# A change to a kernel

A Trainium2 kernel in raw Bass. Each change is traced through the code before it is run; then its result is given, and at the end why.

## The inputs

From the reference program:

~~~python
D_MODEL = 2048
BATCH = 1
SEQ = 512
DEPTH = 1
GRID_W = 64
ROPE_THETA = 10000.0
Q_BLOCK = 128
EPS = 1e-6
HEAD_DIM = 128
HA = 8
HKV = 2
G_A = HA // HKV
HB = 8
QK_NOPE = 128
QK_ROPE = 64
V_DIM = 128
KV_RANK = 512
QK_B = QK_NOPE + QK_ROPE
W_QA = HA * HEAD_DIM
W_KA = HKV * HEAD_DIM
W_VA = HKV * HEAD_DIM
W_QB = HB * QK_B
W_CKV = KV_RANK
W_KPE = QK_ROPE
W_IN = W_QA + W_KA + W_VA + W_QB + W_CKV + W_KPE
MIX_A = HA * HEAD_DIM
MIX_B = HB * V_DIM
MIX_W = MIX_A + MIX_B
D_FF = 4 * D_MODEL
N_MOD = 6
kernel_name = "hybrid_gqa_mla_axialrope_block"
_drawn_inputs = setup_inputs
def setup_inputs(seed: int = 0) -> dict:
    key = jax.random.key(seed)
    ks = jax.random.split(key, 20)
    f = jnp.float32
    def w(k, shape, fan_in):
        return jax.random.normal(k, shape, f) * (fan_in ** -0.5)
    def gain(k, shape):
        return 1.0 + 0.05 * jax.random.normal(k, shape, f)
    L = DEPTH
    return {
        "x": jax.random.normal(ks[0], (BATCH, SEQ, D_MODEL), f),
        "c": jax.random.normal(ks[1], (BATCH, D_MODEL), f),
        "w_ada": w(ks[2], (L, D_MODEL, N_MOD * D_MODEL), D_MODEL),
        "b_ada": 0.02 * jax.random.normal(ks[3], (L, N_MOD * D_MODEL), f),
        "g_pre_attn": gain(ks[4], (L, D_MODEL)),
        "w_in": w(ks[5], (L, D_MODEL, W_IN), D_MODEL),
        "g_q_a": gain(ks[6], (L, HEAD_DIM)),
        "g_k_a": gain(ks[7], (L, HEAD_DIM)),
        "g_ckv": gain(ks[8], (L, KV_RANK)),
        "w_kv_b": w(ks[9], (L, KV_RANK, HB * (QK_NOPE + V_DIM)), KV_RANK),
        "g_out_a": gain(ks[10], (L, MIX_A)),
        "g_out_b": gain(ks[11], (L, MIX_B)),
        "w_out": w(ks[12], (L, MIX_W, D_MODEL), MIX_W),
        "g_post_attn": gain(ks[13], (L, D_MODEL)),
        "g_pre_mlp": gain(ks[14], (L, D_MODEL)),
        "w_mlp_in": w(ks[15], (L, D_MODEL, D_FF), D_MODEL),
        "w_mlp_out": w(ks[16], (L, D_FF, D_MODEL), D_FF),
        "g_post_mlp": gain(ks[17], (L, D_MODEL)),
    }
def setup_inputs(seed=0):
    import zlib
    import numpy as np
    out = dict(_drawn_inputs(seed))
    spreads = {}
    factors = {'g_pre_attn': 7.518,
     'g_q_a': 8.0,
     'g_k_a': 8.0,
     'g_ckv': 3.505,
     'g_out_a': 3.224,
     'g_out_b': 3.352}
    for name, (base, spread) in spreads.items():
        noise = np.random.default_rng([zlib.crc32(name.encode()), seed]).standard_normal(out[name].shape)
        drawn = base * np.exp(spread * noise) if base else spread * noise
        out[name] = __import__('jax').numpy.asarray(drawn.astype(out[name].dtype))
    for name, factor in factors.items():
        out[name] = (out[name] * factor).astype(out[name].dtype)
    return out
~~~

## The kernel

This version passes the check below. Parts that the changes do not touch are left out, as marked.

~~~python
import math
from contextlib import ExitStack
import numpy as np
import concourse.bass as bass
from concourse import mybir
F32, F32R = mybir.dt.float32, mybir.dt.float32r
ACT, ALU, AX = mybir.ActivationFunctionType, mybir.AluOpType, mybir.AxisListType
P = 128
T = 512
NT = T // P
D = 2048
KD = D // P
COLS = 512
NB = D // COLS
QROWS = 2
RING = 4
HEADS = 8
RANK = 512
KR = RANK // P
ROPE_B = 64
D_FF = 4 * D
GROUPS = 8
FCH = D_FF // GROUPS // P
EPS = 1e-6
SCALE_A = 1.0 / math.sqrt(128)
SCALE_B = 1.0 / math.sqrt(128 + ROPE_B)
# ... lines 27 to 35 stand in the diff
def w_after(c):
    return {1: 0, 3: 1, 5: 2, 6: 3} if c < NB else {1: 0, 3: 1, 5: 2}
# ... lines 38 to 45 left out
    after = [u for u, w in w_after(c).items() if w == i][0]
# ... lines 47 to 49 left out
PROJ_RAW = phase_raw(MODS) + 3
PROJ_W = start_n(MODS, 0)
PROJ_BLOCKS = 4
def has_third(b, j):
    return b in (1, PROJ_BLOCKS) or j < 4
def proj_raw(b, j):
    return PROJ_RAW + sum(2 + has_third(c, i) for c in range(1, b + 1) for i in range(UNITS_D) if c < b or i < j)
KV_RAW = proj_raw(PROJ_BLOCKS + 1, 0)
KV_W = PROJ_W + PROJ_BLOCKS * UNITS_D
# ... lines 59 to 84 left out
class At:
    depth = RING
    def __init__(self, const, i=None, per=0):
        assert per % RING == 0
        self.const, self.i, self.per = const, i, per
    def slot(self):
        return self.const % RING
    def count(self, times=1, more=0, each=1):
# ... lines 93 to 103 stand in the diff
    def step(self, instruction):
        instruction.then_inc(self.sem, 1)
        self.n += 1
        self.engine.wait_ge(self.sem, self.loop + self.n)
    def enter(self, i, per):
        self.loop, self.at, self.per = i * per, self.n, per
# ... lines 110 to 112 left out
def build(nc, a, out, x1_dram, y_dram):
    with ExitStack() as ctx:
        sem = lambda name: ctx.enter_context(nc.semaphore(name))
        base, KB = 16512, 1024
        room = ctx.enter_context(nc.sbuf_tensor("room", [P, 53000], F32))
        def sb(name, kb, shape, dtype=F32):
            size = int(np.prod(shape)) * 4
            assert int(kb * KB) + size <= 53000 * 4, name
            return nc.alloc_sbuf_tensor_at(name, [P] + list(shape), dtype, offset=base + int(kb * KB))
# ... lines 122 to 127 left out
        ident = small("ident", [P])
        rot = small("rot", [P])
        ones = small("ones", [P])
# ... lines 131 to 138 left out
        mod_m = small("mod_m", [2 * KD])
# ... lines 140 to 151 left out
        hi = [sb(f"hi{i}", 20 + 4 * i, [QROWS, COLS], F32R) for i in range(RING)]
        lo = [sb(f"lo{i}", 36 + 4 * i, [QROWS, COLS], F32R) for i in range(RING)]
        x_tok = [sb(f"x_tok{t}", at, [D]) for t, at in enumerate((148, 156, 180, 116))]
# ... lines 155 to 161 stand in the diff
        for name, at in (("q", 100), ("qr", 178)):
            stage[name] = (sb(f"{name}_hi", at, [2, T], F32R), sb(f"{name}_lo", at + 4, [2, T], F32R))
        o_hi, o_lo = sb("o_hi", 52, [KD, T], F32R), sb("o_lo", 84, [KD, T], F32R)
        h2_hi, h2_lo = sb("h2_hi", 52, [KD, T], F32R), sb("h2_lo", 84, [KD, T], F32R)
        x_t = sb("x_t", 116, [KD, T])
        x_at = lambda k: x_t[:, KD - 1 - k, :]
# ... lines 168 to 176 stand in the diff
        x_res = sb("x_res", 148, [NT, D])
        start_acc = [sb(f"start_acc{i}", at, [COLS]) for i, at in enumerate((188, 190, 192, 202, 148, 150, 152, 154))]
        sum_at = lambda s, q: start_acc[(4 if s >= 2 else 0) + 2 * (s % 2) + q]
        q_park = sb("q_park", 156, [4, T])
        mod_acc = [sb(f"mod_acc{i}", at, [HALF]) for i, at in enumerate((180, 152, 180, 180))]
# ... lines 182 to 186 left out
        tok = sb("tok", 194, [NT, COLS])
# ... lines 188 to 190 left out
        c_hi, c_lo = sb("c_hi", 186, [KR, T], F32R), sb("c_lo", 148, [KR, T], F32R)
# ... lines 192 to 214 left out
        psum = ctx.enter_context(nc.psum_tensor("bank", [P, 8, COLS], F32))
        bank = [psum[:, i, :] for i in range(8)]
        sets = (bank[0:4], bank[4:8])
# ... lines 218 to 228 left out
        x_d = a["x"].rearrange("b (t p) d -> (b t) p d", p=P)
# ... lines 230 to 235 left out
        raw_used, hi_ready, w_used = sems("raw_used hi_ready w_used")
        dve_own, pool_own = sems("dve_own pool_own")
        x_landed = [sem(f"x_landed{i}") for i in range(NT)]
        vec_landed, const_landed, tab_landed, ones_ready = sems("vec_landed const_landed tab_landed ones_ready")
        vec_turned, vec_ready, exp_c = sems("vec_turned vec_ready exp_c")
        half_summed, heads_out, bias_added = sems("half_summed heads_out bias_added")
        x_sq, x_var, x_sqrt, x_normed, x_turned, x_t_ready = sems("x_sq x_var x_sqrt x_normed x_turned x_t_ready")
        mod_summed, mod_reduced, mod_read = sems("mod_summed mod_reduced mod_read")
        cols_ready, h_hi_ready, h_ready = sems("cols_ready h_hi_ready h_ready")
        copied, c_sq, var_ready, sqrt_ready, rstd_ready = sems("copied c_sq var_ready sqrt_ready rstd_ready")
        tok_ready, turned, turned_out = sems("tok_ready turned turned_out")
        kr_copied, kr_turned, kr_sum, kr_hi_done, kr_ready = sems("kr_copied kr_turned kr_sum kr_hi_done kr_ready")
        c_hi_done, c_ready, kg_hi_done, kg_ready = sems("c_hi_done c_ready kg_hi_done kg_ready")
        q_hi_done, k_hi_done, qk_ready, v_hi_done, v_ready = sems("q_hi_done k_hi_done qk_ready v_hi_done v_ready")
        s_done, nb_ready, exp_done, rt_ready, p_act_ready, p_dve_ready = sems("s_done nb_ready exp_done rt_ready p_act_ready p_dve_ready")
# ... lines 251 to 272 left out
        TURNS = [4, 4, 4, 2, 4]
# ... lines 274 to 279 stand in the diff
        def at_out(n, j):
            r = 3 * j if j < 4 else 2 * j + 4
            if isinstance(n, int):
                return At(OUT_RAW + OUT_RAW_N * n + r), At(OUT_W + OUT_W_N * n + j)
            return At(OUT_RAW + r, n, OUT_RAW_N), At(OUT_W + j, n, OUT_W_N)
# ... lines 285 to 293 left out
        def gate_units(g, j):
# ... lines 295 to 299 left out
            ks = [g * 2 + i // 2] + ([2 * (GROUPS - 1) + i // 2] if first else [])
# ... lines 301 to 323 left out
        def _(sp):
# ... lines 325 to 342 left out
            def start_weights(c, i):
# ... lines 344 to 351 left out
                sp.wait_ge(raw_used, at.count(1, 1 - at.depth))
                for to, width, cols in parts:
                    dst = raw[at.slot()][:].rearrange("p q n -> p (q n)")[:, to:to + 4 * width].rearrange("p (q n) -> p q n", q=4)
# ... lines 355 to 360 stand in the diff
            for i in range(3):
# ... lines 362 to 368 stand in the diff
                            sp.dma_start(raw[at.slot()][:, q, :].rearrange("p (h e) -> p h e", h=HEADS),
                                         q_b[j, :, q, :, P:P + ROPE_B]).then_inc(raw_landed[at.slot()], 16)
# ... lines 371 to 488 left out
            for t in range(NT):
                for half in range(2):
                    sp.wait_ge(out_ready, 4 * t + 2 * half + 2)
                    cols = slice(half * D // 2, (half + 1) * D // 2)
                    sp.dma_start(out_d[t][:, cols], x1_back[t][:, cols]).then_inc(out_saved, 16)
            sp.wait_ge(out_saved, 16 * 2 * NT)
        landings = [0] * START_RING
        landed_at = {}
        twice = [start_w(c, i) for c in range(NB) for i in range(3)] + [start_w(c, 2) for c in range(NB, MODS)]
# ... lines 498 to 504 stand in the diff
            if at.const < OUT_RAW:
                assert at.i is None
                value = landed_at[at.const]
            else:
                slot = at.slot()
# ... lines 510 to 514 left out
        def _(act):
            def split_hi(r, w, pairs=None):
                wait_raw(act, r)
                if w.i is not None or w.const >= RING:
                    act.wait_ge(w_used, w.count(1, 1 - RING))
                for dst, src in (pairs or [(hi[w.slot()][:], raw[r.slot()][:])]):
# ... lines 521 to 529 stand in the diff
                act.wait_ge(x_var, t + 1)
                nc.scalar.activation(stat_s[:, t, 0:1], stat_v[:, t, 0:1], ACT.Sqrt).then_inc(x_sqrt, 1)
            for t in range(NT):
                act.wait_ge(x_landed[t], 16)
# ... lines 534 to 543 left out
            def start_w_hi(c, i):
                at, w = StartAt(start_w(c, i)), At(start_n(c, i))
                flat = lambda x: x[:].rearrange("p q n -> p (q n)")
                dst, src = flat(hi[w.slot()]), flat(raw[at.slot()])
                if c < NB:
                    n = HALF if i < 3 else COLS
                    split_hi(at, w, [(dst[:, 0:n], src[:, 0:n])])
                elif i < 2:
                    split_hi(at, w)
                else:
                    dup = dst[:, 0:COLS].rearrange("p (k m e) -> p k m e", k=4, m=2)
                    one = src[:, 0:4 * ROPE_B].rearrange("p (k e) -> p k e", k=4)
                    split_hi(at, w, [(dup[:, :, m, :], one) for m in range(2)] + [(dst[:, COLS:HALF], src[:, 4 * ROPE_B:4 * ROPE_B + COLS])])
            def start_h(c):
                act.wait_ge(cols_ready, c + 1)
                if c >= NB:
                    act.wait_ge(w_used, start_n(c - NB, 3) + 1)
                for j in range(4):
                    n, k = 4 * c + j, (4 * c + j) % KD
                    if n >= 4:
                        act.wait_ge(h_ready, n - 3)
                    g, b = gsc_a[:, c % NB, j:j + 1], shf_a[:, c % NB, j:j + 1]
                    for dst in (h_f32[j][:], h_hi[:, k, :]):
                        if c < NB:
                            ins = nc.scalar.activation(dst, x_at(k), ACT.Copy, scale=g)
                        else:
                            ins = nc.scalar.activation(dst, x_at(k), ACT.Identity, scale=g, bias=b)
                    ins.then_inc(h_hi_ready, 1)
# ... lines 572 to 580 stand in the diff
            for c in range(1, NB):
# ... lines 582 to 594 left out
            for c in range(NB + 1, MODS):
                start_w_hi(c, 0)
                start_h(c)
# ... lines 598 to 604 stand in the diff
                    act.dma_start(rot[:], a["rot"]).then_inc(tab_landed, 16)
                    act.dma_start(tab_t[:], a["tab_t"]).then_inc(tab_landed, 16)
                    act.dma_start(tab_a[:], a["tab_a"]).then_inc(tab_landed, 16)
# ... lines 608 to 619 stand in the diff
                elif b <= 4:
                    for t in range(NT):
                        nc.scalar.activation(tok[:, t, :], s[t][:], ACT.Copy).then_inc(copied, 1)
                elif b <= 6:
                    for n in range(4):
                        nc.scalar.activation(k_nope[:, 4 * (b - 5) + n, :], s[n][:], ACT.Copy).then_inc(copied, 1)
                else:
                    for t in range(NT):
                        dst = v_lat[:, t, 4 * (b - 7):4 * (b - 7) + 4, :].rearrange("p h e -> p (h e)")
                        nc.scalar.activation(dst, s[t][:], ACT.Copy).then_inc(copied, 1)
            def turned_copy(b):
                for n in range(TURNS[b]):
                    act.wait_ge(turned, TURNS_SUM[b] + n + 1)
                    src = sets[b % 2][n][:]
                    if b == 0:
                        k = 3 * KD + 2 * HEADS + n
                        nc.scalar.activation(ckv[:, n, :], src, ACT.Copy, scale=gains[:, k:k + 1]).then_inc(turned_out, 1)
                    elif b == 3:
                        nc.scalar.activation(k_gqa[:, n, :], src, ACT.Copy).then_inc(turned_out, 1)
                    else:
# ... lines 640 to 646 stand in the diff
                    split_hi(*proj_at(b, j))
                    if b == 1 and j == 0:
                        act.wait_ge(w_used, PROJ_W)
                        nc.scalar.activation(tmp[0][:], bank[4][:], ACT.Copy).then_inc(kr_copied, 1)
                        nc.scalar.activation(q_o[:, HEADS + QH, :], bank[5][:], ACT.Copy, scale=SCALE_B).then_inc(heads_out, 1)
# ... lines 652 to 663 left out
                    if j == 5 and b == 1:
                        act.wait_ge(rstd_ready, 1)
                        for t in range(NT):
                            nc.scalar.activation(tok[:, t, :], sets[0][t][:], ACT.Copy, scale=rstd[:, t, 0:1]).then_inc(copied, 1)
                    if j == 7 and b == 1:
# ... lines 669 to 678 stand in the diff
                    act.wait_ge(s_done, H * 4 - 4)
                if grp:
                    act.wait_ge(bias_added, QH)
                nc.scalar.activation(flat(stage["q"][0][:, bass.ds(h & 1, 1), :]), flat(q_o[:, bass.ds(h + grp * HEADS, 1), :]), ACT.Copy).then_inc(q_hi_done, 1)
            def stage_k(h, pair=None):
                if pair is not None:
                    nc.scalar.activation(flat(stage["qr"][0][:, bass.ds(pair & 1, 1), :]), flat(q_rot[:, bass.ds(pair, 1), :]), ACT.Copy)
                nc.scalar.activation(flat(stage["k"][0][:, bass.ds(h & 1, 1), :]), flat(k_nope[:, bass.ds(h, 1), :]), ACT.Copy).then_inc(k_hi_done, 1)
            def values_hi(dst, g):
# ... lines 688 to 693 stand in the diff
                    b = 4 + (j - 3) // 2
                    act.wait_ge(w_used, KV_W if b == 4 else KV_W + 2 * (b - 4))
                    if b == 4:
                        act.wait_ge(turned, TURNS_SUM[4])
                    copy_out(b)
                if j == 6:
                    act.wait_ge(mod_read, MODS + 2)
# ... lines 701 to 703 left out
                if j == 4:
                    nc.scalar.activation(kg_hi[:], k_gqa[:], ACT.Copy).then_inc(kg_hi_done, 1)
# ... lines 706 to 710 left out
            values_hi(vg1, 1)
# ... lines 712 to 722 stand in the diff
            def stage_values(h):
                nc.scalar.activation(stage["v"][0][:].rearrange("p (c e) -> p c e", c=NT), v_lat[:, :, bass.ds(h, 1), :].rearrange("p t a e -> p t (a e)"),
                                     ACT.Copy).then_inc(v_hi_done, 1)
            def exp(t, H):
                act.wait_ge(nb_ready, H * 4 + (t + 1))
                nc.scalar.activation(prob[:, t, :], bank[t][:], ACT.Exp, bias=top[:, t:t + 1], accum_out=total[:, t:t + 1]).then_inc(exp_done, 1)
# ... lines 729 to 739 left out
            def attend(cur, nxt, after, pair=None):
# ... lines 741 to 759 left out
                if nxt:
                    exp(1, nxt[2])
                    normalise(0, nxt[2])
                    exp(2, nxt[2])
                    normalise(1, nxt[2])
# ... lines 765 to 777 stand in the diff
            attend(A(HEADS - 2), A(HEADS - 1), B(0), 0)
            attend(A(HEADS - 1), B(0), B(1))
            with act.Fori(0, HEADS // 2 - 1) as p:
# ... lines 781 to 787 stand in the diff
            act.wait_ge(s_done, 4 * 2 * HEADS)
            act.wait_ge(pt_done, 4 * 2 * HEADS)
            for k in range(KD):
                if k == KD - 1:
                    act.wait_ge(o_done, 2 * HEADS)
                nc.scalar.activation(o_hi[:, k, :], q_o[:, k, :], ACT.Copy, scale=gains[:, 3 * KD + k:3 * KD + k + 1]).then_inc(o_hi_done, 1)
# ... lines 794 to 935 left out
        def _(dve):
            own = Chain(dve, dve_own)
            tt, ts, stt = nc.vector.tensor_tensor, nc.vector.tensor_scalar, nc.vector.scalar_tensor_tensor
            def split_lo(r, w, pairs=None):
                dve.wait_ge(hi_ready, w.count(1, 1))
                for dst, src, high in (pairs or [(lo[w.slot()][:], raw[r.slot()][:], hi[w.slot()][:])]):
                    ins = tt(dst, src, high.bitcast(F32), ALU.subtract)
                ins.then_inc(raw_used, 1)
# ... lines 944 to 998 left out
            def columns(c):
                dve.wait_ge(mod_reduced, c + 1)
                src, cb = bank[7][:, 4 * (c % 2):4 * (c % 2) + 4], c % NB
                if c < NB:
                    own.step(tt(gsc_a[:, cb, :], src, bias[:, KD + 4 * cb:KD + 4 * cb + 4], ALU.add))
                    dve.sem_inc(mod_read, 1)
                    stt(gsc_a[:, cb, :], gsc_a[:, cb, :], 1.0, gains[:, KD + 4 * cb:KD + 4 * cb + 4], ALU.add, ALU.mult).then_inc(cols_ready, 1)
                else:
                    own.step(tt(shf_a[:, cb, :], src, bias[:, 4 * cb:4 * cb + 4], ALU.add))
                    dve.sem_inc(mod_read, 1)
                    dve.sem_inc(cols_ready, 1)
            def start_w_lo(c, i):
                at, w = StartAt(start_w(c, i)), At(start_n(c, i))
                flat = lambda x: x[:].rearrange("p q n -> p (q n)")
                dst, src, high = flat(lo[w.slot()]), flat(raw[at.slot()]), flat(hi[w.slot()])
                if c < NB:
                    n = HALF if i < 3 else COLS
                    split_lo(at, w, [(dst[:, 0:n], src[:, 0:n], high[:, 0:n])])
                elif i < 2:
                    split_lo(at, w)
                else:
                    four = lambda x: x[:, 0:COLS].rearrange("p (k m e) -> p k m e", k=4, m=2)
                    one = src[:, 0:4 * ROPE_B].rearrange("p (k e) -> p k e", k=4)
                    split_lo(at, w, [(four(dst)[:, :, m, :], one, four(high)[:, :, m, :]) for m in range(2)]
                             + [(dst[:, COLS:HALF], src[:, 4 * ROPE_B:4 * ROPE_B + COLS], high[:, COLS:HALF])])
# ... lines 1024 to 1031 left out
            def norm_x(u):
                if u % 2:
                    t = u // 2
                    dve.wait_ge(x_sq, t + 1)
                    ts(stat_v[:, t, 0:1], stat[:, t, 0:1], 1.0 / D, EPS, ALU.mult, ALU.add).then_inc(x_var, 1)
                    if t:
# ... lines 1038 to 1054 stand in the diff
            h_low(4 * MODS - 3)
            start_w_lo(MODS - 1, 1)
            h_low(4 * MODS - 2)
# ... lines 1058 to 1079 left out
            def add_bias(at, k):
# ... lines 1081 to 1087 left out
                ins.then_inc(raw_used, 1)
                dve.wait_ge(raw_used, at.count(1, 1))
# ... lines 1090 to 1096 stand in the diff
                        nc.vector.tensor_copy(mod_m[:, 0:8], sets[0][0][:, 0:8]).then_inc(mod_read, 1)
                    if b < PROJ_BLOCKS:
                        modulate_wide(at.plus(1), UNITS_D * ((b - 1) % 2) + j, mod_acc[(b - 1) // 2][:], b % 2 == 1 and j == 0)
# ... lines 1100 to 1189 left out
            def modulate_out(n, j, at=None):
                at = at or at_out(n, j)[0]
                if j >= 4:
                    modulate_wide(at.plus(1), n * 4 + (j - 4), mod_acc[3][:], False)
                    return
                acc = ga_acc[:, bass.ds(n & 1, 1), :].rearrange("p a n -> p (a n)") if not isinstance(n, int) else ga_acc[:, n & 1, :]
                for m in range(2):
                    modulate(at.plus(1 + m), 2 * j + m, acc)
                if j == 3:
                    dve.sem_inc(ga_summed, 1)
            def out_units(n, js):
                for j in js:
                    split_lo(*at_out(n, j))
                    modulate_out(n, j)
            def next_out_units(n):
                for j in range(4):
# ... lines 1206 to 1208 left out
                        combine(n)
# ... lines 1210 to 1219 stand in the diff
                cut = lambda x: x.rearrange("p (c e) -> p c e", c=NT)
                tt(cut(stage["v"][1][:]), src.rearrange("p t a e -> p t (a e)"), cut(stage["v"][0][:].bitcast(F32)), ALU.subtract).then_inc(v_ready, 1)
# ... lines 1222 to 1236 left out
            def attend(cur, nxt, after, pair=None):
# ... lines 1238 to 1259 left out
                if nxt:
                    if cur[0] or not after or after[0]:
                        row_max(2, nxt[2])
                        invert(1, nxt[2])
                        row_max(3, nxt[2])
                    invert(2, nxt[2])
# ... lines 1266 to 1278 stand in the diff
                attend(A(h), A(h + 1), A(h + 2))
# ... lines 1280 to 1282 left out
            with dve.Fori(0, HEADS // 2 - 1) as p:
                own.enter(p, 4)
                attend(B(2 * p), B(2 * p + 1), B(2 * p + 2), p + 1)
# ... lines 1286 to 1292 stand in the diff
            own.step(nc.vector.memset(mod_acc[3][:], 0.0))
            for k in range(KD):
                dve.wait_ge(o_hi_done, k + 1)
                stt(o_lo[:, k, :], q_o[:, k, :], gains[:, 3 * KD + k:3 * KD + k + 1], o_hi[:, k, :].bitcast(F32), ALU.mult, ALU.subtract).then_inc(o_ready, 1)
# ... lines 1297 to 1555 left out
        def _(pe):
            mm = nc.tensor.matmul
            def unit_tokens(w, acc, act_hi, act_lo, k0, first, last):
# ... lines 1559 to 1567 left out
            def unit_columns(w, acc, act_hi, act_lo, k0, first, last):
# ... lines 1569 to 1576 left out
                ins.then_inc(w_used, 1)
            pe.wait_ge(const_landed, 16)
            pe.wait_ge(vec_landed, 16 * 7)
# ... lines 1580 to 1589 stand in the diff
                if s:
                    pe.wait_ge(mod_read, s)
                for j in range(4):
                    for m in range(2):
                        c = 4 * (s % 2) + j
                        ins = mm(bank[7][:, c:c + 1], sum_at(s, m)[:, j * P:(j + 1) * P], ones[:, 0:1], start=m == 0, stop=m == 1)
                ins.then_inc(mod_reduced, 1)
# ... lines 1597 to 1615 left out
            def rotary_unit(cb):
# ... lines 1617 to 1619 left out
                for kk in range(4):
                    k = 4 * cb + kk
                    for m in range(2):
                        wh, wl = (x[s][:].rearrange("p q n -> p (q n)")[:, m * COLS + kk * P:m * COLS + (kk + 1) * P] for x in (hi, lo))
                        mm(bank[4 + m][:], wh, h_hi[:, k, :], start=k == 0, stop=False)
                        mm(bank[4 + m][:], wh, h_lo[:, k, :], start=False, stop=False)
# ... lines 1626 to 1656 stand in the diff
                    pe.wait_ge(heads_out, 4)
                latent_unit(cb, 0)
# ... lines 1659 to 1674 left out
            for b in range(1, PROJ_BLOCKS + 1):
                for j in range(UNITS_D):
                    w = PROJ_W + UNITS_D * (b - 1) + j
                    pe.wait_ge(raw_used, proj_raw(b, j) + 1)
# ... lines 1679 to 1685 stand in the diff
                            pe.wait_ge(copied, 4 * (b - 1))
                            if b == 4:
                                pe.wait_ge(mod_read, MODS + 1)
# ... lines 1689 to 1700 left out
                    if j == 4 and b == 4:
# ... lines 1702 to 1707 left out
                        ins.then_inc(mod_reduced, 1)
                    if j == 6:
                        if b >= 3:
                            pe.wait_ge(mod_read, MODS + b - 2)
# ... lines 1712 to 1737 stand in the diff
                if t == 0:
                    pe.wait_ge(qk_ready, H + 1)
                one = lambda x, i: x[:, bass.ds(i, 1), :].rearrange("p a n -> p (a n)")
                cut = lambda x, i: x[:, i, t * P:(t + 1) * P]
                qh, ql = (cut(x, at % 2) for x in stage["q"])
                kh, kl = (one(x, at % 2 if grp else h // 4) for x in stage["k"])
                mm(bank[t][:], qh, kh, start=True, stop=False)
                mm(bank[t][:], qh, kl, start=False, stop=False)
                ins = mm(bank[t][:], ql, kh, start=False, stop=not grp)
                if grp:
                    rh, rl = (cut(x, at // 2 % 2) for x in stage["qr"])
                    krh, krl = (x[:, at % 2, :] for x in (kr_hi, kr_lo))
                    mm(bank[t][:], rh, krh, start=False, stop=False)
                    mm(bank[t][:], rh, krl, start=False, stop=False)
                    ins = mm(bank[t][:], rl, krh, start=False, stop=True)
                ins.then_inc(s_done, 1)
            def turn_probs(t, H):
# ... lines 1755 to 1763 left out
                for c in range(NT):
# ... lines 1765 to 1773 stand in the diff
                if nxt:
                    for t in range(1, NT):
# ... lines 1776 to 1781 stand in the diff
                    v = slice(c * P, (c + 1) * P)
                    mm(bank[6][:], vh[:, v], pt_hi[:, c, :], start=c == 0, stop=False)
                    mm(bank[6][:], vh[:, v], pt_lo[:, c, :], start=False, stop=False)
                    ins = mm(bank[6][:], vl[:, v], pt_hi[:, c, :], start=False, stop=c == NT - 1)
# ... lines 1786 to 1794 stand in the diff
            attend(HEADS - 1, (1, 0, HEADS, 0), vg1, 2)
# ... lines 1796 to 1945 left out
        def _(pool):
            own = Chain(pool, pool_own)
# ... lines 1948 to 1954 stand in the diff
            own.step(nc.gpsimd.memset(kr_lo[0:64, 1, :].bitcast(F32), 0.0))
            def add_squares(H, grp):
# ... lines 1957 to 1959 left out
                tt(sq_sum[:, grp, :], sq_sum[:, grp, :], sq[:], ALU.add).then_inc(sq_ready, 1)
# ... lines 1961 to 2032 left out
~~~

## The check

Each version is built for the chip and then run in the instruction-level simulator with its race detector on. The run must end, and the outputs must be finite and agree with the reference within bounds. A version can fail by a data race, a semaphore race, a deadlock, NaN or inf, wrong values, a read of memory that it has not written, or a refusal by the build. The simulator fills memory that was never written with NaN and refuses most reads of bytes that still belong to an earlier tile.

## Change 1, to the kernel above

~~~diff
--- before.py
+++ after.py
@@ -27,9 +27,8 @@
 SH_A, SC_A, GT_A, SH_M, SC_M, GT_M = [i * D for i in range(6)]
 UNITS_D = KD // QROWS
 TURN_BANK = (4, 5, 7, 4)
-X_BANKS = (0, 1, 2, 3, 4, 5, 6, 3, 4, 5, 6, 7, 4, 5, 6, 7)
-ROT_BANKS = (4, 5, 7, 6)
-START_RING = 2 * RING
+X_BANKS = (0, 1, 2, 3, 4, 5, 6, 7, 4, 5, 6, 7, 4, 5, 6, 7)
+START_RING, PROJ_RING = 2 * RING, 6
 HALF = 2 * COLS
 QH = 7
 MODS = 2 * NB
@@ -93,11 +92,15 @@
         fixed = times * (self.const // each) + more
         return fixed if self.i is None else self.i * (times * self.per // each) + fixed
     def plus(self, n):
-        return At(self.const + n, self.i, self.per)
+        return type(self)(self.const + n, self.i, self.per)
 class StartAt(At):
     depth = START_RING
     def slot(self):
         return (self.const - PROJ_RAW) % START_RING
+class ProjAt(At):
+    depth = PROJ_RING
+    def slot(self):
+        return (self.const - PROJ_RAW) % PROJ_RING
 class Chain:
     def __init__(self, engine, sem):
         self.engine, self.sem, self.n, self.loop = engine, sem, 0, 0
@@ -155,7 +158,7 @@
         h_hi, h_lo = sb("h_hi", 52, [KD, T], F32R), sb("h_lo", 84, [KD, T], F32R)
         prob = sb("prob", 52, [NT, T])
         kg_hi, kg_lo = sb("kg_hi", 60, [2, T], F32R), sb("kg_lo", 64, [2, T], F32R)
-        vg1 = (sb("vg1_hi", 156, [T], F32R), sb("vg1_lo", 158, [T], F32R))
+        vg1 = (sb("vg1_hi", 164, [T], F32R), sb("vg1_lo", 166, [T], F32R))
         k_nope = sb("k_nope", 68, [HEADS, T])
         v_lat = sb("v_lat", 84, [NT, HEADS, P])
         stage = {"v": (sb("v_hi", 108, [T], F32R), sb("v_lo", 110, [T], F32R)), "k": (kg_hi, kg_lo)}
@@ -168,9 +171,9 @@
         q_o = sb("q_o", 116, [2 * HEADS, T])
         z_tok = sb("z_tok", 116, [NT, D])
         q_rot = sb("q_rot", 148, [HEADS // 2, T])
-        k_gqa = sb("k_gqa", 156, [2, T])
-        v_gqa = sb("v_gqa", 160, [NT, 2, P])
-        kr_hi, kr_lo = sb("kr_hi", 164, [2, T], F32R), sb("kr_lo", 168, [2, T], F32R)
+        k_gqa = sb("k_gqa", 164, [2, T])
+        v_gqa = sb("v_gqa", 168, [NT, 2, P])
+        kr_hi, kr_lo = sb("kr_hi", 156, [2, T], F32R), sb("kr_lo", 160, [2, T], F32R)
         ckv = sb("ckv", 172, [KR, T])
         sq = sb("sq", 172, [T])
         sq_sum = sb("sq_sum", 174, [2, T])
@@ -274,6 +277,8 @@
         STATS = {1: 1, 2: 4, 3: 4, 4: 2}
         TURNS_SUM = [int(np.sum(TURNS[:b])) for b in range(len(TURNS) + 1)]
         w_q = a["w_in"].rearrange("l (k p) n -> (l k) p n", p=P)[:, :, Q_B:Q_B + 192 * HEADS].rearrange("k p (h e) -> k p h e", h=HEADS)
+        def raw_at(b, j):
+            return (ProjAt if b < PROJ_BLOCKS else At)(proj_raw(b, j))
         def bias_row(b, j):
             return {1: 0, 2: UNITS_D, 3: UNITS_D + 4}[b] + j
         block = ctx.enter_context(nc.Block())
@@ -355,6 +360,8 @@
                     sp.dma_start(dst, w_in4[c % NB, :, :, cols]).then_inc(raw_landed[at.slot()], 16)
             for s in range(MODS):
                 for u in range(UNITS_D):
+                    if s == 0 and u % 2 == 0:
+                        sp.dma_start(x_tok[u // 2][:], x_d[u // 2]).then_inc(x_landed[u // 2], 16)
                     load(StartAt(start_mod(s, u)), w_ada[u, :, :, (SC_A if s < NB else SH_A) + COLS * (s % NB):][:, :, 0:COLS])
                     if s and u in w_after(s - 1):
                         start_weights(s - 1, w_after(s - 1)[u])
@@ -362,7 +369,7 @@
                 start_weights(MODS - 1, i)
             for b in range(1, PROJ_BLOCKS + 1):
                 for j in range(UNITS_D):
-                    at = At(proj_raw(b, j))
+                    at = raw_at(b, j)
                     if PROJ[b] == "rot":
                         sp.wait_ge(raw_used, at.count(1, 1 - RING))
                         for q in range(QROWS):
@@ -498,7 +505,7 @@
         twice += [proj_raw(PROJ_BLOCKS, j) for j in range(UNITS_D)] + [KV_RAW + 2 * j for j in range(KV_UNITS)]
         for r in range(OUT_RAW):
             two = r in twice
-            slot = (StartAt if r < PROJ_RAW else At)(r).slot()
+            slot = (StartAt if r < PROJ_RAW else ProjAt if r < proj_raw(PROJ_BLOCKS, 0) else At)(r).slot()
             landings[slot] += 32 if two else 16
             landed_at[r] = landings[slot]
         def wait_raw(engine, at):
@@ -521,9 +528,7 @@
                     ins = nc.scalar.activation(dst, src, ACT.Copy)
                 ins.then_inc(hi_ready, 1)
             def proj_at(b, j):
-                return At(proj_raw(b, j)), At(PROJ_W + UNITS_D * (b - 1) + j)
-            for t in range(NT):
-                act.dma_start(x_tok[t][:], x_d[t]).then_inc(x_landed[t], 16)
+                return raw_at(b, j), At(PROJ_W + UNITS_D * (b - 1) + j)
             act.wait_ge(vec_ready, 2)
             nc.scalar.activation(silu_t[:], gains[:, 0:KD], ACT.Exp, scale=-1.0).then_inc(exp_c, 1)
             def x_root(t):
@@ -572,9 +577,9 @@
             def head_park(h, dst):
                 act.wait_ge(w_used, start_n(NB - 1, h // 2) + 1)
                 nc.scalar.activation(dst, bank[h][:], ACT.Copy, scale=SCALE_B).then_inc(heads_out, 1)
+            start_w_hi(0, 0)
             x_copies(0)
             start_h(0)
-            start_w_hi(0, 0)
             for i in range(1, 4):
                 x_copies(i)
                 start_w_hi(0, i)
@@ -598,7 +603,7 @@
                 if c == NB + 1:
                     act.wait_ge(h_hi_ready, KD + 8)
                     act.wait_ge(heads_out, 4)
-                    nc.scalar.activation(q_o[:, HEADS:HEADS + 4, :], q_park[:], ACT.Copy)
+                    nc.scalar.activation(q_o[:, HEADS:HEADS + 4, :], q_park[:], ACT.Copy).then_inc(heads_out, 1)
                 start_w_hi(c, 1)
                 start_w_hi(c, 2)
                 if c == NB + 1:
@@ -608,12 +613,13 @@
                     act.dma_start(tab_b[:], a["tab_b"]).then_inc(tab_landed, 16)
                     act.dma_start(g_q[:], a["g_q_a"].partition_broadcast(P)[:, 0, :]).then_inc(tab_landed, 16)
                     act.dma_start(g_k[:], a["g_k_a"].partition_broadcast(P)[:, 0, :]).then_inc(tab_landed, 16)
-            def copy_out(b):
-                s = sets[b % 2]
+            def copy_out(b, s=None):
+                s = s or sets[b % 2]
                 if b == 0:
                     for t in range(NT):
                         nc.scalar.activation(tok[:, t, :], s[t][:], ACT.Square, accum_out=stat[:, t, 0:1]).then_inc(c_sq, 1)
                 elif b == 3:
+                    act.wait_ge(raw_used, proj_raw(PROJ_BLOCKS, 0))
                     for t in range(NT):
                         nc.scalar.activation(tok[:, t, 0:2 * P], s[t][:, 0:2 * P], ACT.Copy)
                         nc.scalar.activation(v_gqa[:, t, :, :].rearrange("p g e -> p (g e)"), s[t][:, 2 * P:4 * P], ACT.Copy).then_inc(copied, 1)
@@ -640,7 +646,7 @@
                         nc.scalar.activation(q_o[:, 4 * (b - 1) + n, :], src, ACT.Copy, scale=SCALE_A).then_inc(turned_out, 1)
             def rot_copy(n):
                 act.wait_ge(turned, TURNS_SUM[4] + n + 1)
-                nc.scalar.activation(q_rot[:, n, :], bank[ROT_BANKS[n]][:], ACT.Copy, scale=SCALE_B).then_inc(turned_out, 1)
+                nc.scalar.activation(q_rot[:, n, :], bank[n][:], ACT.Copy, scale=SCALE_B).then_inc(turned_out, 1)
             roots = 0
             for b in range(1, PROJ_BLOCKS + 1):
                 for j in range(UNITS_D):
@@ -669,10 +675,6 @@
                         act.wait_ge(kr_sum, 1)
                         nc.scalar.activation(kr_hi[0:64, 0, :], tmp[0][0:64, :], ACT.Copy)
                         nc.scalar.activation(kr_hi[64:128, 1, :], tmp[0][64:128, :], ACT.Copy).then_inc(kr_hi_done, 1)
-            act.wait_ge(turned_out, TURNS_SUM[1])
-            act.wait_ge(tok_ready, 4 * 3)
-            for k in range(KR):
-                nc.scalar.activation(c_hi[:, k, :], ckv[:, k, :], ACT.Copy).then_inc(c_hi_done, 1)
             flat = lambda x: x.rearrange("p a n -> p (a n)")
             def stage_q(grp, h, H):
                 if not isinstance(H, int) or H >= 2:
@@ -688,6 +690,11 @@
                 nc.scalar.activation(dst[0][:].rearrange("p (c e) -> p c e", c=NT), v_gqa[:, :, g, :], ACT.Copy).then_inc(v_hi_done, 1)
             for j in range(KV_UNITS):
                 split_hi(At(KV_RAW + 2 * j), At(KV_W + j))
+                if j == 0:
+                    act.wait_ge(turned_out, TURNS_SUM[1])
+                    act.wait_ge(tok_ready, 4 * 3)
+                    for k in range(KR):
+                        nc.scalar.activation(c_hi[:, k, :], ckv[:, k, :], ACT.Copy).then_inc(c_hi_done, 1)
                 if j == 2:
                     turned_copy(3)
                 if j % 2 and j >= 3:
@@ -712,11 +719,9 @@
             split_hi(*at_out(0, 0))
             act.wait_ge(w_used, KV_W + 6)
             copy_out(7)
+            for n in range(4):
+                rot_copy(n)
             split_hi(*at_out(0, 1))
-            split_hi(*at_out(0, 2))
-            act.wait_ge(w_used, KV_W + 8)
-            copy_out(8)
-            split_hi(*at_out(0, 3))
             def out_his(n, js):
                 for j in js:
                     split_hi(*at_out(n, j))
@@ -765,13 +770,12 @@
                     exp(NT - 1, nxt[2])
             A = lambda h: (0, h, h)
             B = lambda h: (1, h, h + HEADS)
-            for n in range(3):
-                rot_copy(n)
             for t in range(NT):
                 exp(t, 0)
                 if 0 < t < 3:
                     normalise(t - 1, 0)
-            rot_copy(3)
+            act.wait_ge(w_used, KV_W + 8)
+            copy_out(8, sets[1])
             attend(A(0), A(1), A(2))
             with act.Fori(1, HEADS - 2) as h:
                 attend(A(h), A(h + 1), A(h + 2))
@@ -781,7 +785,9 @@
                 attend(B(2 * p), B(2 * p + 1), B(2 * p + 2), p + 1)
                 attend(B(2 * p + 1), B(2 * p + 2), B(2 * p + 3))
             attend(B(HEADS - 2), B(HEADS - 1), None)
+            split_hi(*at_out(0, 2))
             attend(B(HEADS - 1), None, None)
+            split_hi(*at_out(0, 3))
             act.wait_ge(pv_done, 2 * HEADS)
             head_out(2 * HEADS)
             head_squares(2 * HEADS)
@@ -1038,17 +1044,18 @@
                         x_scale(t - 1)
             def between(s):
                 def at(u):
-                    if u == 0:
+                    if u == 1 and s > 1:
                         columns(s - 1)
+                    if u in w_after(s - 1):
+                        start_w_lo(s - 1, w_after(s - 1)[u])
                     if u in (2, 3, 4, 5):
                         h_low(4 * (s - 1) + u - 2)
-                    if u in w_after(s - 1):
-                        start_w_lo(s - 1, w_after(s - 1)[u])
                 return at
             for s in range(MODS):
                 modulate_start(s, between(s) if s else norm_x)
                 if s == 0:
                     x_scale(NT - 1)
+                    columns(0)
             columns(MODS - 1)
             start_w_lo(MODS - 1, 0)
             h_low(4 * MODS - 4)
@@ -1090,7 +1097,7 @@
             for b in range(1, PROJ_BLOCKS + 1):
                 heads = {2: 4, 3: 4, 4: 2}.get(b)
                 for j in range(UNITS_D):
-                    at = At(proj_raw(b, j))
+                    at = raw_at(b, j)
                     split_lo(at, At(PROJ_W + UNITS_D * (b - 1) + j))
                     if j == 0 and b == 4:
                         dve.wait_ge(mod_reduced, MODS + 1)
@@ -1210,10 +1217,6 @@
                     modulate_out(n + 1, j, r)
             values_lo(vg1, 1, 2)
             out_units(0, range(2))
-            dve.wait_ge(mod_reduced, MODS + 3)
-            own.step(nc.vector.tensor_copy(mod_m[:, 16:24], bank[6][:, 0:8]))
-            dve.sem_inc(mod_read, 1)
-            out_units(0, range(2, 3))
             def stage_values(h, H):
                 dve.wait_ge(v_hi_done, H - (HEADS - 3))
                 src = v_lat[:, :, bass.ds(h, 1), :]
@@ -1266,13 +1269,14 @@
                     invert(NT - 1, nxt[2])
             A = lambda h: (0, h, h)
             B = lambda h: (1, h, h + HEADS)
-            split_lo(*at_out(0, 3))
             for t in range(NT):
                 row_max(t, 0)
                 if t:
                     invert(t - 1, 0)
             invert(NT - 1, 0)
-            modulate_out(0, 3)
+            dve.wait_ge(mod_reduced, MODS + 3)
+            own.step(nc.vector.tensor_copy(mod_m[:, 16:24], bank[6][:, 0:8]))
+            dve.sem_inc(mod_read, 1)
             attend(A(0), A(1), A(2))
             with dve.Fori(1, HEADS - 2) as h:
                 own.enter(h - 1, 2)
@@ -1286,7 +1290,9 @@
                 attend(B(2 * p + 1), B(2 * p + 2), B(2 * p + 3))
             own.leave(HEADS // 2 - 1)
             attend(B(HEADS - 2), B(HEADS - 1), None)
+            out_units(0, range(2, 3))
             attend(B(HEADS - 1), None, None)
+            out_units(0, range(3, 4))
             own.step(tt(gsc_m[:], mod_m[:, 0:KD], bias[:, SC_M // P:SC_M // P + KD], ALU.add))
             own.step(stt(gsc_m[:], gsc_m[:], 1.0, gains[:, 2 * KD:3 * KD], ALU.add, ALU.mult))
             tt(shf_m[:, 0:8], mod_m[:, KD:KD + 8], bias[:, SH_M // P:SH_M // P + 8], ALU.add)
@@ -1580,10 +1586,12 @@
             width = 3 * KD + 2 * HEADS + KR
             nc.tensor.transpose(bank[4][:, 0:width], vec_rows[0:width, 0, :], ident[0:width, 0:width]).then_inc(vec_turned, 1)
             nc.tensor.transpose(bank[5][:, 0:6 * KD], vec_rows[0:6 * KD, 1, :], ident[0:6 * KD, 0:6 * KD]).then_inc(vec_turned, 1)
-            def turn_x(cb):
-                for k in range(4 * cb, 4 * cb + 4):
+            def turn_x(k, t):
+                return nc.tensor.transpose(bank[X_BANKS[k]][:, t * P:(t + 1) * P], x_tok[t][:, k * P:(k + 1) * P], ident[:])
+            def turn_xs(ks):
+                for k in ks:
                     for t in range(NT):
-                        ins = nc.tensor.transpose(bank[X_BANKS[k]][:, t * P:(t + 1) * P], x_tok[t][:, k * P:(k + 1) * P], ident[:])
+                        ins = turn_x(k, t)
                     ins.then_inc(x_turned, 1)
             def reduce_start(s):
                 pe.wait_ge(mod_summed, s + 1)
@@ -1626,31 +1634,32 @@
                         ins = mm(bank[4 + m][:], wl, h_hi[:, k, :], start=False, stop=k == KD - 1)
                 ins.then_inc(w_used, 1)
             pe.wait_ge(vec_ready, 2)
-            pe.wait_ge(x_normed, NT)
-            turn_x(0)
-            pe.wait_ge(x_t_ready, 4)
-            turn_x(1)
             pe.wait_ge(ones_ready, 1)
-            reduce_start(0)
+            for t in range(NT):
+                if t == NT - 1:
+                    reduce_start(0)
+                pe.wait_ge(x_normed, t + 1)
+                for k in range(7):
+                    ins = turn_x(k, t)
+                    if t == NT - 1:
+                        ins.then_inc(x_turned, 1)
+            pe.wait_ge(mod_read, 1)
+            turn_xs([7])
             head_unit(0, 0)
             pe.wait_ge(x_t_ready, 8)
-            pe.wait_ge(mod_read, 1)
-            turn_x(2)
+            turn_xs(range(8, 12))
             head_unit(0, 1)
             pe.wait_ge(x_t_ready, 12)
-            turn_x(3)
+            turn_xs(range(12, KD))
             pe.wait_ge(x_t_ready, KD)
+            reduce_start(1)
             head_unit(0, 2)
-            reduce_start(1)
             head_unit(0, 3)
             for cb in range(1, NB):
                 head_unit(cb, 0)
                 head_unit(cb, 1)
-                if cb == NB - 1:
-                    reduce_start(NB)
+                reduce_start(cb + 1)
                 head_unit(cb, 2)
-                if cb < NB - 1:
-                    reduce_start(cb + 1)
                 head_unit(cb, 3)
             for cb in range(NB):
                 if cb == 0:
@@ -1679,7 +1688,7 @@
                     if j == 0:
                         if b == 1:
                             pe.wait_ge(kr_copied, 1)
-                            pe.wait_ge(heads_out, HEADS)
+                            pe.wait_ge(heads_out, HEADS + 1)
                             pe.wait_ge(mod_read, MODS)
                         else:
                             pe.wait_ge(turned_out, TURNS_SUM[b - 1])
@@ -1712,26 +1721,26 @@
                         turn(b - 1)
             def turn_rot(n):
                 for t in range(NT):
-                    ins = nc.tensor.transpose(bank[ROT_BANKS[n]][:, t * P:(t + 1) * P], tok[:, t, n * P:(n + 1) * P], ident[:])
+                    ins = nc.tensor.transpose(bank[n][:, t * P:(t + 1) * P], tok[:, t, n * P:(n + 1) * P], ident[:])
                 ins.then_inc(turned, 1)
-            for i, b in enumerate((5, 6, 7, 8)):
+            def latent_out(b, j, s):
+                pe.wait_ge(raw_used, KV_RAW + 2 * (2 * (b - 5) + j) + 1)
+                unit = unit_columns if b < 7 else unit_tokens
+                unit(At(KV_W + 2 * (b - 5) + j), s, c_hi, c_lo, 2 * j, j == 0, j == 1)
+            for b in (5, 6, 7):
                 pe.wait_ge(copied, 4 * (b - 1))
                 if b == 5:
                     pe.wait_ge(turned_out, TURNS_SUM[4])
                     pe.wait_ge(c_ready, KR)
                 for j in range(2):
-                    pe.wait_ge(raw_used, KV_RAW + 2 * (2 * i + j) + 1)
-                    unit = unit_columns if b < 7 else unit_tokens
-                    unit(At(KV_W + 2 * i + j), sets[b % 2], c_hi, c_lo, 2 * j, j == 0, j == 1)
-            pe.wait_ge(mod_summed, MODS + 3)
+                    latent_out(b, j, sets[b % 2])
+            pe.wait_ge(tok_ready, 4 * 4)
+            pe.wait_ge(copied, 4 * 7)
+            for n in range(4):
+                turn_rot(n)
             pe.wait_ge(copied, 4 * 8)
-            for n in range(8):
-                ins = mm(bank[6][:, n:n + 1], mod_acc[2][:, n * P:(n + 1) * P], ones[:, 0:1], start=True, stop=True)
-            ins.then_inc(mod_reduced, 1)
-            pe.wait_ge(tok_ready, 4 * 4)
-            for n in range(3):
-                turn_rot(n)
-            pe.wait_ge(copied, 4 * 9)
+            latent_out(8, 0, sets[1])
+            pe.wait_ge(turned_out, TURNS_SUM[5])
             pe.wait_ge(kr_ready, 1)
             pe.wait_ge(kg_ready, 1)
             def scores(grp, h, H, t, at):
@@ -1765,9 +1774,17 @@
                     ins = nc.tensor.transpose(bank[TURN_BANK[t]][:, c * P:(c + 1) * P], prob[:, t, c * P:(c + 1) * P], ident[:])
                 ins.then_inc(p_turned, 1)
             def attend(H, nxt, values, values_n):
+                if H == 0:
+                    pe.wait_ge(exp_done, 1)
+                    scores(*nxt[0:3], 0, nxt[3])
+                    pe.wait_ge(mod_summed, MODS + 3)
+                    pe.wait_ge(copied, 4 * 9)
+                    for n in range(8):
+                        ins = mm(bank[6][:, n:n + 1], mod_acc[2][:, n * P:(n + 1) * P], ones[:, 0:1], start=True, stop=True)
+                    ins.then_inc(mod_reduced, 1)
                 turn_probs(0, H)
                 turn_probs(1, H)
-                if nxt:
+                if H and nxt:
                     scores(*nxt[0:3], 0, nxt[3])
                 turn_probs(2, H)
                 turn_probs(3, H)
@@ -1776,6 +1793,8 @@
                         scores(*nxt[0:3], t, nxt[3])
                 pe.wait_ge(pt_done, H * 4 + 4)
                 pe.wait_ge(v_ready, values_n)
+                if H == 0:
+                    pe.wait_ge(mod_read, MODS + 3)
                 pe.wait_ge(o_done, H)
                 vh, vl = values
                 for c in range(NT):
@@ -1786,9 +1805,7 @@
                 ins.then_inc(pv_done, 1)
             for t in range(NT):
                 scores(0, 0, 0, t, 0)
-            pe.wait_ge(mod_read, MODS + 3)
-            turn_rot(3)
-            pe.wait_ge(turned_out, TURNS_SUM[5])
+            latent_out(8, 1, sets[1])
             vg0 = stage["v"]
             for h in range(HEADS - 1):
                 attend(h, (0, h + 1, h + 1, h + 1), *((vg0, 1) if h < HEADS // 2 else (vg1, 2)))
@@ -1948,7 +1965,7 @@
             tt = nc.gpsimd.tensor_tensor
             nc.gpsimd.memset(ones[:], 1.0).then_inc(ones_ready, 1)
             pool.wait_ge(ones_ready, 1)
-            pool.wait_ge(raw_used, PROJ_RAW)
+            pool.wait_ge(heads_out, HEADS)
             own.step(nc.gpsimd.memset(kr_hi[64:128, 0, :].bitcast(F32), 0.0))
             own.step(nc.gpsimd.memset(kr_hi[0:64, 1, :].bitcast(F32), 0.0))
             own.step(nc.gpsimd.memset(kr_lo[64:128, 0, :].bitcast(F32), 0.0))
~~~

### Trace

1. The diff, hunk by hunk:
   - `X_BANKS` uses bank 7; `ROT_BANKS` is dropped; `PROJ_RING = 6`, `ProjAt` and `raw_at` are added.
   - vg1 goes to 164, k_gqa to 164, v_gqa to 168, kr_hi/kr_lo to 156/160.
   - The x_tok loads go from ACT to SP. `start_w_hi(0, 0)` comes earlier.
   - The q_park copy now increments `heads_out`; PE waits for HEADS + 1.
   - `copy_out` takes a set argument, and b == 3 gains a raw_used wait.
   - `rot_copy` uses bank n and moves to just after `copy_out(7)`.
   - The c_hi split moves into the KV loop. out units 2 and 3 move to the end of attention, on ACT and DVE.
   - DVE `columns` moves, and so does the mod_m[16:24] copy.
   - PE: x transposes go per token tile and the reduce order changes. `turn_rot` comes before `latent_out(8, 0)`; `latent_out(8, 1)` follows the first scores. The bank 6 reduce enters attend(0).
   - Pool's zero fill waits on `heads_out`.

2. Does the change from eight raw slots to six, then to four, overwrite an unread slot? The start phases hold 8 + 4·12 + 3·11 = 89 loads, plus 3, so PROJ_RAW = 92. Load 92+k takes slot k, last used by start load 84+k. The depth-6 wait asks for 87+k uses, which covers it. Block 1 has 24 loads and blocks 2 and 3 have 20 each, so R = proj_raw(4, 0) = 156, slot 0. Loads 153, 154 and 155 have offsets 61, 62, 63, which are slots 1, 2, 3. Load 156 waits for 153 uses, so load 152 (offset 60, slot 0) is finished. Load 157 takes slot 1 and waits for 154, covering load 153; 158 and 159 follow likewise. The ring change holds.

3. Are the moved small buffers free? kr_hi/kr_lo cover 156 to 164, exactly q_park (4·2 KiB at 156). ACT copies q_park out and increments `heads_out`. The count now reaches nine, with the bank[5] copy at b == 1 last by the raised PE constant. Pool's wait for eight therefore lies past the q_park copy in ACT's FIFO order. k_gqa and v_gqa at 164 to 172 are first written by block 3, whose ACT copies wait for `raw_used` at 156, after all ring-6 loads are consumed; `turned_copy(3)` comes later still. The raw slots' own addresses are in left-out lines, so their exact placement is not settled here.

4. Can bank 7 be hit by both an x transpose and a reduction? `reduce_start(0)` writes bank 7, DVE's `columns(0)` reads it and raises `mod_read`, and PE waits `mod_read >= 1` before `turn_xs([7])`. Next, `reduce_start(1)` sits after `x_t_ready >= KD`, when all copies out of the x banks are made. That closes both directions. DVE reaches `columns(0)` after `x_scale(NT - 1)`; PE's reduction precedes its wait for the last x_normed, so no cycle forms.

5. Does the KV order deadlock? ACT's split of out unit 1 needs W = KV_W+9, hence w_used KV_W+6; PE has done blocks 5 to 7 by then, six units. PE's `turn_rot` needs copied 28, given by `copy_out(6)` at j = 7. `latent_out(8, 0)` needs copied 32, from `copy_out(7)`. Later, attend(0) needs exp_done 1, then copied 36, which comes from `copy_out(8, sets[1])` after the four exps. ACT's wait `w_used >= KV_W + 8` is met by `latent_out(8, 1)`, which PE issues before attend. The printed waits show no cycle.

6. What does the moved `rot_copy` write? Its line is `activation(q_rot[:, n, :], bank[n][:], ...)`. `q_rot = sb("q_rot", 148, [HEADS // 2, T])`: 4·512·4 bytes = 8 KiB, offsets 148 to 156 KiB, with q_rot[n] at 148+2n. The other user of that range is `c_lo`: `sb("c_lo", 148, [KR, T], F32R)`, also 4·512·4 = 8 KiB, 148 to 156. Thus q_rot[n] is c_lo[n], byte for byte.

7. Is c_lo finished with when `rot_copy` runs? In the earlier order PE issued both units of block 8, then `turn_rot(0..2)`. The rot_copy wait on `turned` followed those units, and the Trainium skill's TensorE page states that matmuls complete in program order. So every c_lo read was behind the wait.
   In the changed order PE runs: blocks 5, 6, 7; `turn_rot(0)` to `turn_rot(3)`; wait copied 32; `latent_out(8, 0, sets[1])`; wait `turned_out >= TURNS_SUM[5]`; four score tiles; `latent_out(8, 1, sets[1])`. `latent_out` passes `c_hi, c_lo` with k0 = 2j, so unit 0 is handed chunks 0 and 1, and unit 1 chunks 2 and 3. The body of unit_tokens is left out, but the call hands it c_lo as its low half.

8. Does any wait hold ACT off until unit 0 has read? ACT waits only `turned >= TURNS_SUM[4] + n + 1`, from transposes issued before `latent_out(8, 0)`. Conversely, PE waits for copied 32, raised by `copy_out(7)`, just ahead of the rot copies in ACT's queue. Its raw_used wait, KV_RAW + 13, comes from DVE's low split of KV unit 6, whose high half ACT made inside the KV loop. None covers rot_copy(0) or rot_copy(1). The `turned_out` wait stands after unit 0. So ACT's writes of 148 to 152 and PE's reads of c_lo[0:2] are unordered.

9. What of unit 1? It comes after `turned_out >= TURNS_SUM[5]`, which orders all four rot copies before it. Chunks 2 and 3 of c_lo then hold rotary queries instead of the low part of the latent, on every schedule. That would spoil v_lat for heads 4 to 7. The unordered pair in step 8 is met earlier.

10. Forecast: ring slots, bank 7 and kr placement close on the printed lines. The q_rot writes over c_lo do not. First comes the unordered ACT write against the PE read in block 8's first unit, which the race detector should report; the certain wrong operand in its second unit ranks after it.

Verdict before the run: it fails with a data race (chance of passing: 4 in 100).

### Result

The version failed with a data race.

~~~text
RaceCondition: Single-core race (core 0)
READ(x_t_112) without proper synchronization with prior op WRITE(x_t_112) which is Activation instruction #11, but this READ is only synchronized with Activation instructions through #9.
Prior Instruction I-1368 : ACT Activation wait:S[x_turned]>=1 out=[dt.float32@x_t_112_set+7680:[[8192, 128], [1, 512]]] in=[dt.float32@bank_set:[[4096, 128], [1, 512]], 0, 1, 0] func=ActivationFunctionType.Copy  update:S[x_t_ready]++1
Current Instruction I-1376 : ACT Activation wait:S[cols_ready]>=1 out=[dt.float32@h_f32_0_144_set:[[512, 128], [1, 512]]] in=[dt.float32@x_t_112_set+7680:[[8192, 128], [1, 512]], 0, dt.float32@gsc_a_58_set:[[16, 128], [1, 1]], 0] func=ActivationFunctionType.Copy 
~~~

## Trying a fix

The message pairs I-1368, ACT's Copy from bank 0 into x_t at byte 7680, `x_at(0)`, with I-1376, the Copy of `start_h(0)` that reads it. I-1376 waits only `cols_ready >= 1`. Formerly PE waited `x_t_ready >= 4` before `reduce_start(0)`, so `cols_ready` covered the copies; the moved reduction precedes the last x transposes. ACT needs its own `x_t_ready >= 4`; later columns follow PE's wait for KD.
Two more faults need mending. Steps 8 and 9 hold: `rot_copy` overwrites c_lo, so both block 8 units must precede `turn_rot`. And at s = 1, u = 5, `start_w_lo(0, 2)` now precedes `h_low(3)`: its high half likely follows `x_copies(2)`, hence `turn_xs(range(8, 12))` and `head_unit(0, 0)`, which needs `h_low(3)`, a cycle.

~~~diff
--- before.py
+++ after.py
@@ -580,4 +580,5 @@
             start_w_hi(0, 0)
             x_copies(0)
+            act.wait_ge(x_t_ready, 4)
             start_h(0)
             for i in range(1, 4):
@@ -1047,8 +1048,8 @@
                     if u == 1 and s > 1:
                         columns(s - 1)
+                    if u in (2, 3, 4, 5):
+                        h_low(4 * (s - 1) + u - 2)
                     if u in w_after(s - 1):
                         start_w_lo(s - 1, w_after(s - 1)[u])
-                    if u in (2, 3, 4, 5):
-                        h_low(4 * (s - 1) + u - 2)
                 return at
             for s in range(MODS):
@@ -1735,10 +1736,10 @@
                 for j in range(2):
                     latent_out(b, j, sets[b % 2])
+            pe.wait_ge(copied, 4 * 8)
+            latent_out(8, 0, sets[1])
+            latent_out(8, 1, sets[1])
             pe.wait_ge(tok_ready, 4 * 4)
-            pe.wait_ge(copied, 4 * 7)
             for n in range(4):
                 turn_rot(n)
-            pe.wait_ge(copied, 4 * 8)
-            latent_out(8, 0, sets[1])
             pe.wait_ge(turned_out, TURNS_SUM[5])
             pe.wait_ge(kr_ready, 1)
@@ -1806,5 +1807,4 @@
             for t in range(NT):
                 scores(0, 0, 0, t, 0)
-            latent_out(8, 1, sets[1])
             vg0 = stage["v"]
             for h in range(HEADS - 1):
~~~

The four copies raise `x_t_ready` to 4 before ACT waits, and none depends on `start_h(0)`, so the wait closes the race without a cycle. Both block 8 units now end before the transposes that release `rot_copy`, and `copied >= 32` also frees banks 0 to 3. DVE delivers `h_low(3)` before waiting for weight 2. The remaining risk is another dependency through left-out lines, such as a `heads_out` count or a buffer address, that these early faults hid. Chance of passing: 66 in 100.

The patched version passed the check.

The run confirms the three mends together, not on a chip; no hunk was tested alone. The wait cures the `x_t` race. The `c_lo` mend keeps banks 0 to 3 and set 1 but gives up `latent_out(8, 1)` after the first scores, and `turn_rot` before block 8. The `h_low` cycle rests partly on a guess at left-out lines. Not "at byte 7680": the offset counts elements, 15·512.

## Why change 1 failed

The rule comes from the message: a later ACT read of `x_t` needs a semaphore path back to the ACT write, or an explicit drain between the two; queue order alone does not count. Before the change that path ran from `x_t_ready` through PE's wait, `mod_reduced` and DVE's `columns(0)`.

Two rules cover the other mends. Once `c_lo` is written, a buffer that shares bytes with it may be written only after PE's last read of `c_lo`. A producer must not stand in its queue behind a wait that its own product releases. No run separates these two.

Chip: unclear. The Trainium skill's VectorE page says that AWS's compiler treats a same-engine read-after-write as needing a semaphore. The page's measurements are of DVE and of a ScalarE accumulator output used as scale. One intervening DVE op removed the DVE case; here other ACT copies likely intervene.

The trace in hindsight. The forecast of a data race was right by a wrong cause: the trace chose `q_rot` over `c_lo`, while the message names `x_t`. Step 4 examined `reduce_start(0)` for bank 7 and cycles, but never asked what the removed `x_t_ready` wait of 4 had protected.

Step 10 is false where it says "First comes the unordered ACT write against the PE read in block 8's first unit". First is the read in `start_h(0)`. The counts recomputed (92, 156, 28, KV_RAW + 13) hold.

Step 6 is loose in calling `c_lo` "the other user of that range": `x_tok[0]`, `start_acc[4]` to `start_acc[7]`, `mod_acc[1]` and `x_res` also lie in or across 148 to 156, and the trace does not check them. Steps 6 to 9 describe a second fault that the printed placements bear out, although no run reported it; the patched version keeps the placements and orders both block 8 units before the rotary copies.

Step 1 names the move of DVE's `columns` but not the swap of `h_low` and `start_w_lo` in the same hunk, and no step follows it. `unit_tokens`, `head_unit` and `x_copies` are left out, so the likely cycle there is not settled by the result.

To carry over. When a reduction or other cross-engine step is issued earlier, list each wait that stood before it and ask which pair of accesses to the same bytes, on one engine or on two, relied on it through the semaphore that step feeds.
